# A change to a kernel

A Trainium2 kernel in raw Bass. Each change is traced through the code before it is run; then its result is given, and at the end why.

## The inputs

From the reference program:

~~~python
D_MODEL = 1024
BATCH = 1
SEQ = 1024
DEPTH = 1
CONV_WIDTH = D_MODEL
CONV_K = 3
N_Q_HEADS = 16
N_KV_HEADS = 4
HEAD_DIM = 64
ATTN_WIDTH = N_Q_HEADS * HEAD_DIM
KV_WIDTH = N_KV_HEADS * HEAD_DIM
WINDOW = 128
BLOCK = 128
N_BRANCHES = 2
EPS = 1e-6
NEG_INF = -1e30
IN_SIZES = (CONV_WIDTH, CONV_WIDTH, CONV_WIDTH, CONV_WIDTH,
            ATTN_WIDTH, KV_WIDTH, KV_WIDTH, ATTN_WIDTH,
            N_BRANCHES * D_MODEL)
IN_COLS = sum(IN_SIZES)
SPLIT_POINTS = tuple(int(c) for c in np.cumsum(IN_SIZES)[:-1])
N_MEM = 256
MIX_WIDTH = D_MODEL
POOL_WIDTH = MIX_WIDTH // 2
POOL_GROUPS = 4
POOL_GROUP_DIM = POOL_WIDTH // POOL_GROUPS
POOL_WINDOWS = (2, 4, 8, 16)
GLA_VALUE_WIDTH = MIX_WIDTH - POOL_WIDTH
GLA_KEY_WIDTH = GLA_VALUE_WIDTH // 2
GLA_HEADS = 4
GLA_DK = GLA_KEY_WIDTH // GLA_HEADS
GLA_DV = GLA_VALUE_WIDTH // GLA_HEADS
GLA_GATE_RANK = 16
GLA_GATE_NORMALIZER = 16.0
GLA_CHUNK = 64
OFF_Q = POOL_WIDTH
OFF_K = OFF_Q + GLA_KEY_WIDTH
XATTN_HEADS = 4
def setup_inputs(seed=0):
    out = dict(first_inputs(seed))
    for name, value in second_inputs(seed + 1).items():
        if name != "x":
            out[name + "_2"] = value
    return out
def setup_inputs(seed=0):
    import zlib
    import numpy as np
    out = dict(_drawn_inputs(seed))
    spreads = {}
    factors = {'q_norm_g': 8.0,
     'k_norm_g': 8.0,
     'sinks': 25.643,
     'gate_b': 8.0,
     'gk_b_2': 3.309,
     'gla_norm_w_2': 3.01,
     'norm_xattn_w_2': 8.0,
     'norm_mem_w_2': 7.201,
     'ffn_conv_b_2': 46.766,
     'norm_ffn_w_2': 8.0}
    for name, (base, spread) in spreads.items():
        noise = np.random.default_rng([zlib.crc32(name.encode()), seed]).standard_normal(out[name].shape)
        drawn = base * np.exp(spread * noise) if base else spread * noise
        out[name] = __import__('jax').numpy.asarray(drawn.astype(out[name].dtype))
    for name, factor in factors.items():
        out[name] = (out[name] * factor).astype(out[name].dtype)
    return out
~~~

## The kernel

This version passes the check below. Parts that the changes do not touch are left out, as marked.

~~~python
from contextlib import ExitStack
import concourse.bass as bass
from concourse import mybir
F32 = mybir.dt.float32
F32R = mybir.dt.float32r
U32 = mybir.dt.uint32
ALU = mybir.AluOpType
ACT = mybir.ActivationFunctionType
AX_X = mybir.AxisListType.X
P = 128
D = 1024
S = 1024
KT = D // P
HALF = 512
NB = S // P
EPS = 1e-6
NEG = -1e30
V_C, B_C, C_C, Z_C, Q_C, K_C, V_A, Z_A, G_A, G_B = 0, 8, 16, 24, 32, 40, 42, 44, 52, 60
HEADS, KV, DH = 16, 4, 64
MEM = 256
POOL_WINDOWS = (2, 4, 8, 16)
CHUNK = 64
XHEADS, XD = 4, 256
# ... lines 24 to 32 stand in the diff
T_WO = T_YA + 16
T_P = T_WO + 8
T_GL = T_P + 4
T_QK = T_GL + 1
T_V = T_QK + 4
T_R = T_V + 4
# ... lines 39 to 66 left out
class Tally:
    def __init__(self, eng, sem):
        self.eng, self.sem, self.base, self.n, self.i, self.per = eng, sem, 0, 0, None, 0
# ... lines 70 to 72 left out
    def add(self, ins):
        self.n += 1
        ins.then_inc(self.sem, 1)
    def link(self, ins):
        self.add(ins)
        self.eng.wait_ge(self.sem, self.value())
# ... lines 79 to 85 left out
def hybrid_then_mixer_kernel(nc, x, norm_g, w_in, conv_w, q_norm_g, k_norm_g, sinks, w_conv_out, w_attn_out,
# ... lines 87 to 91 left out
    with ctx:
        def sem(name):
            return ctx.enter_context(nc.semaphore(name))
        BIG = KT * S * 4
# ... lines 96 to 99 left out
        A, B, C, DD, E = (base0 + n * BIG for n in range(5))
        WRING = base0 + 5 * BIG
        def at(name, shape, dtype, offset):
            size = 4
            for n in shape[1:]:
                size *= n
            assert offset + size <= end0, (name, offset + size - end0)
            return nc.alloc_sbuf_tensor_at(name, shape, dtype, offset=offset)
# ... lines 108 to 112 left out
        def keep(name, shape, dtype):
            t = at(name, shape, dtype, top[0])
            size = 4
            for n in shape[1:]:
                size *= n
            top[0] += (size + 31) // 32 * 32
            return t
        R = keep("R", [P, S], F32)
        ident = keep("ident", [P, P], F32)
        ones = keep("ones", [P, P], F32)
        head_ones = keep("head_ones", [P, P], F32)
# ... lines 124 to 130 stand in the diff
        gcols = keep("gcols", [P, 2], F32)
        gkq = keep("gkq", [P, 1], F32)
        eps = keep("eps", [P, 1], F32)
        idle_act = keep("idle_act", [P, 8], F32)
        idle_dve = keep("idle_dve", [P, 8], F32)
        holds = [0]
        rq = keep("rq", [P, NB, 2, 4, 2], F32)
        small = keep("small", [P, 7, 2, 4], F32)
# ... lines 139 to 148 left out
        TMP = top[0]
# ... lines 150 to 152 left out
        vraw = at("vraw", [P, 2, S], F32, TMP)
# ... lines 154 to 157 left out
        cv = at("cv", [P, S + 2], F32, TMP + 4 * S)
        zt = at("zt", [P, S], F32, E + 24576)
        th = at("th", [P, S], F32, E + 28672)
        h1 = at("h1", [P, HALF], F32, TMP + 8 * S + 32)
        xhi = at("xhi", [P, KT, S], F32R, A)
        xlo = at("xlo", [P, KT, S], F32R, B)
        xraw = at("xraw", [P, NB, D], F32, C)
        xt32 = at("xt32", [P, KT, S], F32, E)
# ... lines 166 to 178 stand in the diff
        qhd = [at(f"q_hi_twice{n}", [P, 4 * P], F32R, E + 20480 + 2048 * n) for n in range(2)]
        qlo = [at(f"qlo{n}", [P, 4 * P], F32R, TMP + 8 * S + 32 + 2048 * n) for n in range(2)]
        ohi = at("ohi", [P, KT, S], F32R, DD)
        olo = at("olo", [P, KT, S], F32R, E)
        yc32 = at("yc32", [P, KT, S], F32, E)
# ... lines 184 to 242 left out
        HB = NB // 2
# ... lines 244 to 249 left out
        def ps(n):
            return bank[n // 2][:, n % 2, :]
# ... lines 252 to 259 left out
        s_acc = sem("acc_ready")
        s_free = sem("acc_free")
        s_pt = sem("params_transposed")
        s_pcol = sem("pcol_ready")
# ... lines 264 to 275 left out
        s_r = sem("r_ready")
        s_dve = sem("dve_order")
        s_ksq = sem("k_squares")
        s_kms = sem("k_mean_square")
        s_krs = sem("k_root")
        s_kn = sem("k_normed")
        s_khi = sem("k_hi")
# ... lines 283 to 290 stand in the diff
        s_phi = sem("unit_hi")
        s_plo = sem("unit_lo")
        s_vlo = sem("v_lo")
        s_s = sem("scores_ready")
# ... lines 295 to 378 left out
        s_gfin_loaded = sem("gfin_loaded")
        s_out_squared = sem("out_squared")
        s_out_normed = [sem(f"out_normed{n}") for n in range(2)]
        s_out_inverse = sem("out_inverse")
# ... lines 383 to 391 stand in the diff
        spill = nc.dram_tensor("x_spill", [P, KT * S], F32).ap()
        spill_v = spill.rearrange("p (k s) -> p k s", k=KT)
        conv_spill = nc.dram_tensor("conv_spill", [P, KT * S], F32).ap().rearrange("p (k s) -> p k s", k=KT)
        vo_spill = nc.dram_tensor("mem_v_out_spill", [P, KT * KT * P], F32).ap()\
            .rearrange("p (f k n) -> p f k n", f=KT, k=KT)
        block = ctx.enter_context(nc.Block())
        def cut(start, n):
            return slice(start, start + n) if isinstance(start, int) else bass.ds(start, n)
        def first_block(b):
            return isinstance(b, int)
# ... lines 402 to 409 left out
        def _(sp):
            def load(t, slot, src):
                if not isinstance(t, int) or t >= 2:
                    sp.wait_ge(s_wlo, t - 1)
                k = src.shape[1]
                sp.dma_start(wraw[slot][:, 0:k, :], src).then_inc(s_w[slot], 16)
            def loads(t0, n, *srcs):
                m = len(srcs)
                with sp.Fori(0, n // m) as i:
                    for j, (w, c, step) in enumerate(srcs):
                        load(m * i + (t0 + j), (t0 + j) % 2, w[:, :, bass.ds(i * step + c, 1), :]
                             .rearrange("p k t n -> p k (t n)"))
            x_v = x[0].rearrange("(b p) d -> p b d", p=P)
            def load_x(n):
                b, c = slice(n // 2 * 4, n // 2 * 4 + 4), slice(n % 2 * HALF, (n % 2 + 1) * HALF)
                sp.dma_start(xraw[:, b, c], x_v[:, b, c]).then_inc(s_x[n], 16)
            load(0, 0, w1[:, :, K_C, :])
            load_x(0)
            load_x(1)
            load(1, 1, w1[:, :, K_C + 1, :])
            load_x(2)
            load_x(3)
# ... lines 432 to 440 stand in the diff
            loads(T_YA, 16, (w1, G_A, 1), (tiles(w_conv_out[0]), 0, 1))
            wo = tiles(w_out[0])
            loads(T_WO, 8, (wo, 0, 2), (wo, 1, 2))
            win2 = w_in_2[0]
# ... lines 445 to 490 left out
        def _(pool):
            built = Tally(pool, s_const)
            built.link(pool.memset(ident[:, :], 0.0))
            built.link(pool.affine_select(out=ident[:, :], in_=ident[:, :], compare_op=ALU.not_equal, fill=1.0,
                                          base=0, pattern=[[-1, P]], channel_multiplier=1))
            built.link(pool.memset(eps[:, :], EPS))
            built.link(pool.memset(ones[:, :], 1.0))
            built.link(pool.memset(head_ones[:, :], 0.0))
            built.link(pool.memset(half_sel[:, :], 0.0))
# ... lines 500 to 505 stand in the diff
            built.link(pool.affine_select(out=mask_rest[:, :], in_=mask_rest[:, :], compare_op=ALU.is_ge, fill=NEG,
                                          base=P, pattern=[[-1, 2 * P]], channel_multiplier=1))
            built.link(pool.memset(mask_first[:, 0:P], NEG))
            built.link(pool.tensor_copy(mask_first[:, P:2 * P], mask_rest[:, P:2 * P]))
            assert built.n == CONSTS
# ... lines 511 to 519 left out
            for dst, src in late:
                pool.dma_start(dst, src).then_inc(s_par2, 16)
# ... lines 522 to 530 left out
            pool.wait_ge(s_sf, KV)
# ... lines 532 to 544 left out
            pool.wait_ge(s_acc, 2 * T_YA)
# ... lines 546 to 549 left out
            pool.wait_ge(s_acc, 2 * T_WO)
# ... lines 551 to 558 left out
            pool.wait_ge(s_acc, 2 * T_P)
# ... lines 560 to 563 left out
            pool.wait_ge(s_acc, 2 * T_XQ)
# ... lines 565 to 577 left out
            pool.wait_ge(s_acc, 2 * T_LAST)
# ... lines 579 to 581 left out
        def _(pe):
            def each(sem, base):
                return lambda k, h: None if h else (sem, base + k + 1)
            def dense(t, slot, hi, lo, k_tiles=KT, ready=None, banks=None):
                pe.wait_ge(s_wlo, t + 1)
                for h in range(2):
                    if banks is CONV_BANKS and h == 1:
                        pe.wait_ge(s_free, 2 * t)
                    elif not isinstance(t, int) or t >= 2:
                        pe.wait_ge(s_free, 2 * t + (h - 3))
                    acc = ps(2 * slot + h if banks is None else banks[slot][h])
                    for k in range(k_tiles):
                        if ready is not None and ready(k, h) is not None:
                            pe.wait_ge(*ready(k, h))
                        xh, xl = hi[:, k, h * HALF:(h + 1) * HALF], lo[:, k, h * HALF:(h + 1) * HALF]
                        pe.matmul(acc, whi[slot][:, k, :], xh, start=(k == 0), stop=False)
                        pe.matmul(acc, whi[slot][:, k, :], xl, start=False, stop=False)
                        last = pe.matmul(acc, wlo[slot][:, k, :], xh, start=False, stop=(k == k_tiles - 1))
                    last.then_inc(s_acc, 1)
# ... lines 601 to 605 left out
            pe.wait_ge(s_const, CONSTS)
            pe.wait_ge(s_par1, 16)
            pe.transpose(ps(7)[:, 0:KT], rows[0:KT, 0, :], ident[0:KT, 0:KT]).then_inc(s_pt, 1)
            def ring_bank(user):
                at_ = ring.index(user)
                if at_ == 3:
                    pe.wait_ge(s_pcol, 1)
                if at_ >= 4:
                    before = ring[at_ - 4]
                    if before == "r0":
                        pe.wait_ge(s_r, 1)
# ... lines 617 to 635 left out
            def key_step(t, n):
# ... lines 637 to 643 left out
                if k == KT - 1:
                    last.then_inc(s_acc, 1)
# ... lines 646 to 655 left out
            pe.wait_ge(s_r, 1)
            pe.wait_ge(s_par, 16 * (N_PAR - 1))
            pe.wait_ge(s_par2, 16 * N_PAR2)
            pe.transpose(ps(6)[:, 0:ROWS0], rows[0:ROWS0, 0, :], ident[0:ROWS0, 0:ROWS0])
            for n in range(2):
# ... lines 661 to 696 stand in the diff
                if u:
                    pe.wait_ge(s_sf, u)
                keys = slice(b * P, (b + 2) * P)
                for hh in range(4):
                    o = ps(4 + hh // 2)[:, (hh % 2) * 2 * P:(hh % 2 + 1) * 2 * P]
                    pe.matmul(o, qhd[u % 2][:, hh * P:(hh + 1) * P], kst[:, g, keys], start=True, stop=False)
                    last = pe.matmul(o, qlo[u % 2][:, hh * P:(hh + 1) * P], kst[:, g, keys], start=False, stop=True)
# ... lines 704 to 713 left out
            def weigh(u):
                b, g = u // 4, u % 4
                pe.wait_ge(s_ptlo, u + 1)
                if u:
                    pe.wait_ge(s_od, u)
                for kb in range(2):
                    pe.matmul(ps(3), vst[:, b + kb, g, :], pthi[:, kb, :], start=(kb == 0), stop=False)
# ... lines 721 to 731 stand in the diff
            weigh(last_u - 3)
            dense(T_Z, T_Z % 2, xhi, xlo, banks=CONV_BANKS)
            turn(last_u - 1)
            weigh(last_u - 2)
            pe.wait_ge(s_sf, last_u)
            dense(T_Z + 1, (T_Z + 1) % 2, xhi, xlo, banks=Z_BANKS)
            weigh(last_u - 1)
            dense(T_Z + 2, T_Z % 2, xhi, xlo)
# ... lines 740 to 751 left out
            with pe.Fori(0, 4) as i:
                for j in range(2):
                    dense(2 * i + (T_WO + j), (T_WO + j) % 2, mhi, mlo,
                          ready=lambda k, h: (s_mlo, k + h + 1) if h == 0 or k == KT - 1 else None)
# ... lines 756 to 761 left out
            for h in range(2):
# ... lines 763 to 768 left out
                last.then_inc(s_acc, 1)
            pe.wait_ge(s_pw_loaded, 16)
            for g in range(4):
                for h in range(2):
                    n = 2 * g + h
                    pe.wait_ge(s_p_windows, g + 1)
                    if n == 0:
                        pe.wait_ge(s_r, 4)
# ... lines 777 to 853 left out
            def part(t, h, acc, hi, lo, sem, value):
# ... lines 855 to 1001 left out
            for n in FF_GROUPS:
# ... lines 1003 to 1014 left out
                with pe.Fori(0, 4) as i:
                    for j in range(2):
                        dense(2 * i + (t + j), (t + j) % 2, fhi, flo, k_tiles=n,
                              ready=lambda k, h, n=n, done=done: (s_ffn_lo, 2 * (done - n + k) + h + 1))
# ... lines 1019 to 1029 left out
            def last_steps(n, k0, k1):
# ... lines 1031 to 1039 left out
                if k1 == FF_GROUPS[-1]:
                    last.then_inc(s_acc, 2)
# ... lines 1042 to 1059 left out
        def _(act):
            def split(t, slot):
                act.wait_ge(s_w[slot], 16 * (t // 2 + 1))
                if t >= 2:
                    act.wait_ge(s_acc, 2 * (t - 1))
                n, m = 4 if T_W2P <= t < T_XQ else KT, 16 if t == T_GL else P
                act.activation(whi[slot][:, 0:n, 0:m], wraw[slot][:, 0:n, 0:m], ACT.Copy).then_inc(s_whi, 1)
            def split_at(i, m, t0):
                slot = t0 % 2
                act.wait_ge(s_w[slot], i * (8 * m) + 16 * (t0 // 2 + 1))
                act.wait_ge(s_acc, i * (2 * m) + 2 * (t0 - 1))
                act.activation(whi[slot][:, :, :], wraw[slot][:, :, :], ACT.Copy).then_inc(s_whi, 1)
# ... lines 1072 to 1077 left out
            def par(dst, src):
                act.dma_start(dst, src).then_inc(s_par if n_par[0] else s_par1, 16)
# ... lines 1080 to 1093 left out
            act.activation(pcol[:, 0:KT], ps(7)[:, 0:KT], ACT.Copy).then_inc(s_pcol, 1)
            act.wait_ge(s_pcol, 1)
            def x_square(b):
# ... lines 1097 to 1100 left out
                act.activation(sq[0][:, :], xraw[:, b, :], ACT.Square, accum_out=xss[:, b:b + 1]).then_inc(s_sq, 1)
            for n in range(2 * KT):
# ... lines 1103 to 1115 left out
                if n == KT + 3 or n == 2 * KT - 1:
                    b = n - KT - 3
                    act.wait_ge(s_sq, b + 4)
                    act.activation(xroot[:, b:b + 4], xss[:, b:b + 4], ACT.Sqrt, bias=eps[:, 0:1],
                                   scale=1.0 / D).then_inc(s_rs, 1)
            act.wait_ge(s_acc, 3)
            split(2, 0)
            for t in range(2):
                act.wait_ge(s_free, 3 + t)
                act.activation(rk[t][:, :], kraw[:, t, :], ACT.Square).then_inc(s_ksq, 1)
            split(3, 1)
# ... lines 1127 to 1167 stand in the diff
                               ACT.Copy, scale=0.0)
            def unit_hi(b, g):
                if not first_block(b) or g >= 2:
                    hold(act, s_s, 4 * b + (g - 1))
                cur = cut(b * P, P)
# ... lines 1173 to 1183 left out
            def turned_hi(u):
# ... lines 1185 to 1187 left out
                act.activation(pthi[:, :, :], bank[3][:, :, :], ACT.Copy).then_inc(s_pthi, 1)
            def keep_o(u, b, g):
                q = 64 * (g % 2)
                cur = cut(b * P, P)
                act.activation(q32[q:q + 64, g // 2, :, cur],
                               ps(3)[64 - q:P - q, :].rearrange("p (h n) -> p h n", h=4), ACT.Copy).then_inc(s_oc, 1)
            def attend(b):
                for g in range(KV):
                    u = 4 * b + g
                    if first_block(b):
                        split(T_CONV + g + 1, (T_CONV + g + 1) % 2)
# ... lines 1199 to 1209 stand in the diff
            attend(0)
            with act.Fori(1, NB) as b:
                attend(b)
            last_u = 4 * NB
# ... lines 1214 to 1224 left out
            for i in range(2):
                for jj in range(4):
# ... lines 1227 to 1235 left out
                    act.activation(zth[:, :], zraw[:, :], ACT.Tanh, scale=0.5).then_inc(s_zt, 1)
                    hold(act, s_zof, i * 4 + (jj + 1))
                    act.activation(ohi[:, bass.ds(i * 4 + jj, 1), :].rearrange("p a n -> p (a n)"), zo[:, :],
                                   ACT.Copy).then_inc(s_zhi, 1)
            def gates(i, t0, g0, n0):
                for h in range(2):
                    hold(act, s_free, i * 4 + (2 * t0 + h + 1))
                    act.activation(tv[:, h * HALF:(h + 1) * HALF], tv[:, h * HALF:(h + 1) * HALF], ACT.Tanh,
                                   scale=0.5, bias=hgb[:, bass.ds(i + g0, 1)]).then_inc(s_gt, 1)
# ... lines 1245 to 1248 left out
            for h in range(2):
                half = slice(h * HALF, (h + 1) * HALF)
                for f in range(KT):
                    act.wait_ge(s_conv_back[4 * h + f // 2], 16)
                    act.activation(ohi[:, f, half], yc32[:, f, half], ACT.Copy).then_inc(s_chi, 1)
# ... lines 1254 to 1263 left out
            def merged_hi(f, n, cols):
                act.wait_ge(s_mg, n)
                act.activation(mhi[:, f, cols], merged[:, f, cols], ACT.Copy).then_inc(s_mhi, 1)
# ... lines 1267 to 1271 left out
            def residual(n, t0, hi, g):
                with act.Fori(0, 4) as i:
                    for j in range(2):
# ... lines 1275 to 1277 left out
                        act.activation(hi[:, bass.ds(f, 1), :], resid[:, bass.ds(f, 1), :], ACT.Copy,
                                       scale=pcol[:, bass.ds(f + g, 1)]).then_inc(s_xhi, 1)
                        hold(act, s_sum, f + (8 * n - 1))
                        act.activation(sq[j][:, :].rearrange("p (a n) -> p a n", a=1), resid[:, bass.ds(f, 1), :],
                                       ACT.Square).then_inc(s_sq, 1)
# ... lines 1283 to 1286 left out
            def log_gates(m):
                for h in range(2):
# ... lines 1289 to 1292 left out
                    act.activation(ghalf[:, :], ghalf[:, :], ACT.Ln, bias=ones[:, 0:1]).then_inc(s_gate_ln, 1)
            def gate_exps(m):
# ... lines 1295 to 1298 left out
                for h in range(2):
# ... lines 1300 to 1303 left out
                    act.activation(ghalf[:, :], gsum[:, half], ACT.Exp, scale=1.0 / 16).then_inc(s_gk_exp, 1)
                    act.wait_ge(s_gk_used, n + 1)
                    act.activation(ghalf[:, :], gsum[:, half], ACT.Exp, scale=-1.0 / 16)
                    act.activation(gk[:, m, half], gk[:, m, half], ACT.Exp, scale=1.0 / 16).then_inc(s_gk_exp, 1)
# ... lines 1308 to 1324 left out
            def gla_copy(b):
# ... lines 1326 to 1329 left out
                act.activation(gket[b % 2][:, :], ps(2)[:, 0:2 * P], ACT.Copy).then_inc(s_gla_copied, 1)
# ... lines 1331 to 1341 left out
            def gla_root(b):
# ... lines 1343 to 1345 left out
                act.activation(groot[:, :], bank[2][:, 0, 2 * P:2 * P + 4], ACT.Sqrt, bias=eps[:, 0:1],
                               scale=1.0 / P).then_inc(s_gla_o_root, 1)
# ... lines 1348 to 1422 left out
            for c in range(4):
                act.wait_ge(s_mem_turned, c + 1)
                for f in range(2 * c, 2 * c + 2):
                    last = act.activation(mthi[:, f, :], ps(4 + c)[:, (f % 2) * MEM:(f % 2 + 1) * MEM], ACT.Copy,
                                          scale=pcol[:, PCOL["norm_mem_w_2"] + f:PCOL["norm_mem_w_2"] + f + 1])
# ... lines 1428 to 1431 left out
            def x_exps(u):
# ... lines 1433 to 1436 left out
                for a in range(2):
                    b = 2 * j + a
                    last = act.activation(xsx[j % 2][:, a, :], ps(4 + j % 2)[:, a * MEM:(a + 1) * MEM], ACT.Exp,
                                          bias=nm[j % 2][:, a:a + 1], scale=xpos[:, b:b + 1],
# ... lines 1441 to 1479 left out
            def result_root(h):
                blocks = slice(HB * h, HB * h + HB)
# ... lines 1482 to 1484 left out
            def result_norm(b):
                act.wait_ge(s_out_inverse, b // HB + 1)
                act.activation(y[:, b, :], y[:, b, :], ACT.Copy, scale=oinv[:, b:b + 1]).then_inc(s_out_normed[1], 1)
            root(3)
            t, done = T_FF, 0
            for n in FF_GROUPS:
                with act.Fori(0, n) as i:
# ... lines 1492 to 1496 left out
                    for h in range(2):
# ... lines 1498 to 1500 left out
                        act.activation(fhi[:, bass.ds(i, 1), h * HALF:(h + 1) * HALF]
                                       .rearrange("p a n -> p (a n)"), yv[:, h * HALF:(h + 1) * HALF],
                                       ACT.Copy).then_inc(s_ffn_hi, 1)
# ... lines 1504 to 1527 left out
        def _(dve):
            order = Tally(dve, s_dve)
            def split(t, slot):
                dve.wait_ge(s_whi, t + 1)
                n = 4 if isinstance(t, int) and T_W2P <= t < T_XQ else KT
                if isinstance(t, int) and t == T_GL:
                    dve.tensor_tensor(whi[slot][:, :, 16:32], wraw[slot][:, :, 0:16],
                                      whi[slot][:, :, 0:16].bitcast(F32), ALU.subtract).then_inc(s_wlo, 1)
                    return
                dve.tensor_tensor(wlo[slot][:, 0:n, :], wraw[slot][:, 0:n, :], whi[slot][:, 0:n, :].bitcast(F32),
                                  ALU.subtract).then_inc(s_wlo, 1)
            def evac(t, h, slot, dst, parts=(0, P), bank_at=None):
                dve.wait_ge(s_acc, 2 * t + (h + 1))
                lo, hi = parts
                acc = ps(2 * slot + h if bank_at is None else bank_at)
                ins = dve.tensor_tensor(dst, acc[lo:hi, :], R[lo:hi, h * HALF:(h + 1) * HALF], ALU.mult)
                return ins
# ... lines 1545 to 1550 left out
            def inverse(n):
                for h in range(2):
                    dve.wait_ge(s_rs, 2 * n + h + 1)
                    dve.reciprocal(R[:, h * HALF:(h + 1) * HALF], ps(4 + h)).then_inc(s_r, 1)
                dve.wait_ge(s_r, 2 * n + 2)
# ... lines 1556 to 1567 left out
            def first_diag(h):
                dve.wait_ge(s_rs, h + 1)
                blocks = slice(4 * h, 4 * h + 4)
                order.link(dve.reciprocal(xinv[:, blocks], xroot[:, blocks]))
                dve.tensor_tensor(xdiag[:, h, :, :], ident[:, :].rearrange("p (a n) -> p a n", a=1)
                                  .broadcast_to([P, 4, P]), xinv[:, blocks].rearrange("p (b a) -> p b a", a=1)
                                  .broadcast_to([P, 4, P]), ALU.mult).then_inc(s_sum, 4)
            def first_r(h):
                dve.wait_ge(s_ms, h + 1)
                dve.tensor_copy(R[:, h * HALF:(h + 1) * HALF], ps(4 + ring.index(f"r{h}") % 4)).then_inc(s_r, 1)
                dve.wait_ge(s_r, h + 1)
            def keys(t, h):
                dve.wait_ge(s_acc, 2 * h + t + 1)
                half = slice(h * HALF, (h + 1) * HALF)
                dve.tensor_tensor(kraw[:, t, half], ps(2 * t + h), R[:, half], ALU.mult).then_inc(s_free, 1)
# ... lines 1583 to 1590 left out
            keys(0, 0)
            keys(1, 0)
            first_diag(1)
            dve.wait_ge(s_par2, 16 * N_PAR2)
            order.link(dve.tensor_tensor(gkq[:, :], gcols[:, 0:1], gcols[:, 1:2], ALU.mult))
            split(2, 0)
# ... lines 1597 to 1640 stand in the diff
                dve.wait_ge(s_phi, 4 * b + (g + 1))
                dve.tensor_tensor(qlo[g % 2][q:q + 64, :].rearrange("p (h n) -> p h n", h=4), q32[q:q + 64, g // 2, :, cur],
                                  qhd[g % 2][q:q + 64, :].bitcast(F32).rearrange("p (h n) -> p h n", h=4),
                                  ALU.subtract).then_inc(s_plo, 1)
            def sum_o(u, b, g):
# ... lines 1646 to 1684 left out
            def conv_part(b, g):
# ... lines 1686 to 1688 left out
                dst = (tv, zt, zt, zt)[g]
                for h in range(2):
                    evac(t, h, 0, dst[:, hs[h]], bank_at=CONV_BANKS[g % 2][h]).then_inc(s_free, 1)
                dve.wait_ge(s_free, 8 * b + (2 * (T_CONV + g) + 2))
# ... lines 1693 to 1708 left out
            def attend(b):
                for g in range(KV):
                    u = 4 * b + g
                    split(u + (T_CONV + 1), (g + 1) % 2)
                    unit_lo(b, g)
                    if not first_block(b) or g >= 1:
                        normalise(u - 1, (g - 1) % 2)
                    if not first_block(b) or g >= 2:
# ... lines 1717 to 1725 stand in the diff
            attend(0)
            with dve.Fori(1, NB) as b:
                order.enter(b, 18, 1)
                attend(b)
# ... lines 1730 to 1746 left out
            for i in range(2):
                for jj in range(4):
# ... lines 1749 to 1762 left out
                    dve.tensor_tensor(olo[:, fs, :].rearrange("p a n -> p (a n)"), zo[:, :],
                                      ohi[:, fs, :].rearrange("p a n -> p (a n)").bitcast(F32),
                                      ALU.subtract).then_inc(s_zlo, 1)
            def branch(t0, n0, last):
                def merge(i, h):
                    dve.wait_ge(s_gt, i * 2 + (n0 + h + 1))
                    dve.wait_ge(s_acc, i * 4 + (2 * t0 + 2 + h + 1))
# ... lines 1770 to 1780 left out
                def gate_evac(i):
                    for h in range(2):
                        evac(2 * i + t0, h, t0 % 2, tv[:, h * HALF:(h + 1) * HALF]).then_inc(s_free, 1)
                def conv_lo(h):
                    half = slice(h * HALF, (h + 1) * HALF)
                    for f in range(KT):
                        dve.wait_ge(s_chi, KT * h + f + 1)
                        dve.tensor_tensor(olo[:, f, half], yc32[:, f, half], ohi[:, f, half].bitcast(F32),
                                          ALU.subtract).then_inc(s_clo, 1)
# ... lines 1790 to 1823 left out
            def residual(n, t0, hi, lo, g):
                with dve.Fori(0, 4) as i:
                    for j in range(2):
# ... lines 1827 to 1830 left out
                        for h in range(2):
                            dve.wait_ge(s_acc, 2 * t + (h + 1))
# ... lines 1833 to 1837 left out
            dve.wait_ge(s_late, LATE_CONSTS)
            order.link(dve.memset(stats[:, :], 0.0))
            inverse(1)
            for g, w in enumerate(POOL_WINDOWS):
                t, slot = T_P + g, (T_P + g) % 2
                for h in range(2):
                    evac(t, h, slot, pool32[:, g, h * HALF:(h + 1) * HALF]).then_inc(s_free, 1)
# ... lines 1845 to 1847 left out
                while step < w:
                    dst = bufs[0][:, :]
# ... lines 1850 to 1912 left out
            for n in range(T_QK + 1, T_W2P - 1):
                dst = qk32[:, n - T_QK, :] if n < T_V else gv32[:, n - T_V, :] if n < T_R else r32[:, n - T_R, :]
# ... lines 1915 to 2169 left out
            def result_sum(h):
                blocks = slice(HB * h, HB * h + HB)
                dve.tensor_reduce(osum[:, blocks], osq[:, blocks, :], AX_X, ALU.add).then_inc(s_out_summed, 1)
            def result_inverse(h):
                blocks = slice(HB * h, HB * h + HB)
# ... lines 2175 to 2227 left out
~~~

## The check

Each version is built for the chip and then run in the instruction-level simulator with its race detector on. The run must end, and the outputs must be finite and agree with the reference within bounds. A version can fail by a data race, a semaphore race, a deadlock, NaN or inf, wrong values, a read of memory that it has not written, or a refusal by the build. The simulator fills memory that was never written with NaN and refuses most reads of bytes that still belong to an earlier tile.

## Change 1, to the kernel above

~~~diff
--- before.py
+++ after.py
@@ -24,9 +24,10 @@
 FF = 2816
 FF_TILES = FF // P
 FF_GROUPS = (8, 8, 6)
-T_KV = 0
-T_Q = T_KV + 4
-T_CONV = T_Q + 8
+Q_TILES = (2, 3, 4, 5, 6, 7, 10, 11)
+SUMS_BEHIND = (4, 4, 5, 6, 8, 9, 11, 12)
+V_TILES = (8, 9)
+T_CONV = 12
 T_Z = T_CONV + 32
 T_YB = T_Z + 8
 T_YA = T_YB + 16
@@ -124,7 +125,7 @@
         mask_rest = keep("mask_rest", [P, 2 * P], F32)
         late = top[0]
         mask_first = keep("mask_first", [P, 2 * P], F32)
-        half_sel = keep("half_sel", [P, 30], F32)
+        sel_r = keep("half_select", [P, 30], F32R)
         pcol = keep("pcol", [P, PCOLS], F32)
         hgb = keep("hgb", [P, 16], F32)
         sink = keep("sink", [P, HEADS], F32)
@@ -166,13 +167,17 @@
         xdiag = at("x_diag", [P, 2, 4, P], F32, TMP + 4 * S)
         xss, xroot, xinv = (at(name, [P, NB], F32, TMP + 13824 + 32 * n)
                             for n, name in enumerate(("x_square_sums", "x_root", "x_inverse")))
+        xinv2 = at("x_inverse_square", [P, NB], F32, TMP + 13824 + 96)
+        half_sel = at("half_sel", [P, 30], F32, TMP + 13824 + 128)
         q32 = at("q32", [P, 2, 4, S], F32, C)
-        sqq = at("sqq", [P, 2, 4, S], F32, E)
+        qsq = [at(f"q_squares{n}", [P, S], F32, E + 4096 + 4096 * n) for n in range(2)]
+        qsq_lo = [at(f"q_squares_lo{n}", [P, S], F32R, E + 4096 + 4096 * n) for n in range(2)]
+        qsq_hi = [at(f"q_squares_hi{n}", [P, S], F32R, E + 12288 + 4096 * n) for n in range(2)]
+        qsum = at("q_sums", [8, S], F32, E + 28672)
         kst = at("k_stacked", [P, KV, P + S], F32R, DD)
         vst = at("v_stacked", [P, NB + 1, KV, P], F32R, DD + 18432)
         kraw = at("kraw", [P, 2, S], F32, DD + 18432)
         rk = [at("rk0", [P, S], F32, DD + 26624), at("rk1", [P, S], F32, TMP + 8 * S)]
-        sq16 = at("sq16", [16, S], F32, TMP + 8 * S)
         Sx = [at(f"Sx{n}", [P, 4, 2 * P], F32, E + 4096 + 4096 * n) for n in range(2)]
         pthi = at("pthi", [P, 2, 4 * P], F32R, E + 12288)
         ptlo = at("ptlo", [P, 2, 4 * P], F32R, E + 16384)
@@ -283,8 +288,11 @@
         s_klo = sem("k_lo")
         s_qsq = sem("q_squares")
         s_qms = sem("q_mean_square")
-        s_q16 = sem("q_sums_copied")
-        s_q16t = sem("q_sums_turned")
+        s_qsq_hi = sem("q_squares_hi")
+        s_qsq_lo = sem("q_squares_lo")
+        s_qsum = sem("q_sums_copied")
+        s_qsum_t = sem("q_sums_turned")
+        s_qvar = sem("q_sums_scaled")
         s_qrs = sem("q_root")
         s_vt = sem("v_transposed")
         s_v = sem("v_ready")
@@ -383,9 +391,11 @@
         s_out_summed = sem("out_summed")
         s_out_root = sem("out_root")
         CONV_BANKS = ((0, 1), (2, 1))
+        V_BANKS = (4, 5, 4, 5)
+        SUM_BANKS = (4, 6)
         Z_BANKS = ((0, 1), (2, 4))
         ring = list(range(15)) + ["r0", 15, "r1"]
-        CONSTS, LATE_CONSTS = 15, 19
+        CONSTS, LATE_CONSTS = 16, 19
         def tiles(w):
             return w.rearrange("(k p) (t n) -> p k t n", p=P, n=P)
         w1 = tiles(w_in[0])
@@ -432,9 +442,9 @@
             for f in range(KT):
                 sp.wait_ge(s_xc, f + 5)
                 sp.dma_start(spill_v[:, f, :], xt32[:, f, :]).then_inc(s_spill, 16)
-            load(2, 0, w1[:, :, V_A, :])
-            load(3, 1, w1[:, :, V_A + 1, :])
-            loads(T_Q, 8, (w1, Q_C, 2), (w1, Q_C + 1, 2))
+            for t in range(2, T_CONV):
+                c = Q_C + Q_TILES.index(t) if t in Q_TILES else V_A + t - V_TILES[0]
+                load(t, t % 2, w1[:, :, c, :])
             loads(T_CONV, 32, (w1, V_C, 1), (w1, C_C, 1), (w1, B_C, 1), (w1, Z_C, 1))
             loads(T_Z, 8, (w1, Z_A, 2), (w1, Z_A + 1, 2))
             loads(T_YB, 16, (w1, G_B, 1), (tiles(w_attn_out[0]), 0, 1))
@@ -500,6 +510,7 @@
             for h in range(2):
                 built.link(pool.memset(head_ones[64 * h:64 * h + 64, 64 * h:64 * h + 64], 1.0))
                 built.link(pool.memset(half_sel[64 * h:64 * h + 64, 14 + h:15 + h], 1.0))
+            built.link(pool.tensor_copy(sel_r[:, :], half_sel[:, :]))
             built.link(pool.memset(mask_rest[:, :], 0.0))
             built.link(pool.affine_select(out=mask_rest[:, :], in_=mask_rest[:, :], compare_op=ALU.is_gt, fill=NEG,
                                           base=0, pattern=[[1, 2 * P]], channel_multiplier=-1))
@@ -661,36 +672,53 @@
                 m = 4 * FF_TILES
                 last = pe.transpose(ps(7)[:, n * m:(n + 1) * m], rows[0:m, 1 + n, :], ident[0:m, 0:m])
             last.then_inc(s_pt, 1)
-            dense(2, 0, xhi, xlo, ready=lambda k, h: (s_free, 3) if h and k == 0 else None)
-            dense(3, 1, xhi, xlo)
-            pe.wait_ge(s_ksq, 2)
-            pe.wait_ge(s_r, 2)
-            pe.wait_ge(s_pcol, 2)
-            for n in range(4):
-                pe.matmul(ps(4 + n), head_ones[:, :], rk[n // 2][:, (n % 2) * HALF:(n % 2 + 1) * HALF],
-                          start=True, stop=True).then_inc(s_kms, 1)
-            with pe.Fori(0, 4) as i:
-                for j in range(2):
-                    dense(2 * i + (T_Q + j), (T_Q + j) % 2, xhi, xlo)
-            pe.wait_ge(s_qsq, 8)
-            pe.wait_ge(s_free, 2 * T_CONV)
-            for h in range(2):
-                for j in range(8):
-                    last = pe.matmul(ps(h)[0:16, :], half_sel[:, 14 - 2 * j:30 - 2 * j],
-                                     sqq[:, j // 4, j % 4, h * HALF:(h + 1) * HALF], start=(j == 0), stop=(j == 7))
+            def key_sums():
+                pe.wait_ge(s_ksq, 2)
+                pe.wait_ge(s_r, 2)
+                pe.wait_ge(s_pcol, 2)
+                for n in range(4):
+                    pe.matmul(ps(4 + n), head_ones[:, :], rk[n // 2][:, (n % 2) * HALF:(n % 2 + 1) * HALF],
+                              start=True, stop=True).then_inc(s_kms, 1)
+            def query_sums(n):
+                m = n % 4
+                pe.wait_ge(s_qsq_lo, n + 1)
+                if n == 0:
+                    pe.wait_ge(s_krs, 4)
+                if n == 4:
+                    pe.wait_ge(s_qsum, 2)
+                for h in range(2):
+                    for part in (qsq_hi, qsq_lo):
+                        last = pe.matmul(ps(6 + h)[0:8, :], sel_r[:, 14 - 2 * m:22 - 2 * m],
+                                         part[n % 2][:, h * HALF:(h + 1) * HALF],
+                                         start=(m == 0 and part is qsq_hi), stop=(m == 3 and part is qsq_lo))
                 last.then_inc(s_qms, 1)
-            pe.wait_ge(s_krs, 4)
-            for c in range(4):
+            def turn_sums(i):
+                pe.wait_ge(s_qsum, 2 * i + 2)
+                for b in range(NB):
+                    last = pe.transpose(ps(SUM_BANKS[i])[:, b * 8:(b + 1) * 8], qsum[:, b * P:(b + 1) * P],
+                                        ident[0:8, 0:8])
+                last.then_inc(s_qsum_t, 1)
+            def turn_v(c):
                 for n in range(4):
                     b, f = 2 * c + n // 2, n % 2
-                    last = pe.transpose(ps(4 + c)[:, n * P:(n + 1) * P], vraw[:, f, b * P:(b + 1) * P], ident[:, :])
+                    last = pe.transpose(ps(V_BANKS[c])[:, n * P:(n + 1) * P], vraw[:, f, b * P:(b + 1) * P], ident[:, :])
                 last.then_inc(s_vt, 1)
-            pe.wait_ge(s_q16, 2)
-            for b in range(NB):
-                last = pe.transpose(ps(3)[:, b * 16:(b + 1) * 16], sq16[:, b * P:(b + 1) * P], ident[0:16, 0:16])
-            last.then_inc(s_q16t, 1)
-            pe.wait_ge(s_klo, 4)
-            pe.wait_ge(s_vlo, 4)
+            dense(2, 0, xhi, xlo, ready=lambda k, h: (s_free, 3) if h and k == 0 else None)
+            key_sums()
+            for t in range(3, T_CONV):
+                dense(t, t % 2, xhi, xlo)
+                for n in range(8):
+                    if t == SUMS_BEHIND[n]:
+                        query_sums(n)
+                if t == 7:
+                    turn_sums(0)
+                if t == 10:
+                    pe.wait_ge(s_qvar, 1)
+                    for c in range(2):
+                        turn_v(c)
+            for c in range(2, 4):
+                pe.wait_ge(s_vlo, c - 1)
+                turn_v(c)
             def scores(u):
                 b, g = u // 4, u % 4
                 pe.wait_ge(s_plo, u + 1)
@@ -721,11 +749,19 @@
                     last = pe.matmul(ps(3), vst[:, b + kb, g, :], ptlo[:, kb, :], start=False, stop=(kb == 1))
                 last.then_inc(s_o, 1)
             for u in range(4 * NB):
+                if u == 2:
+                    pe.wait_ge(s_qvar, 2)
                 if u >= 2:
                     turn(u - 2)
                 if u >= 3:
                     weigh(u - 3)
                 dense(u + T_CONV, u % 2, xhi, xlo, banks=CONV_BANKS)
+                if u == 0:
+                    query_sums(7)
+                    pe.wait_ge(s_klo, 4)
+                    pe.wait_ge(s_vlo, 4)
+                if u == 1:
+                    turn_sums(1)
                 scores(u)
             last_u = 4 * NB
             turn(last_u - 2)
@@ -1127,41 +1163,68 @@
             act.wait_ge(s_pt, 2)
             act.activation(pcol[:, KT:ROWS0], ps(6)[:, KT:ROWS0], ACT.Copy)
             act.activation(pcol[:, ROWS0:PCOLS], ps(7)[:, 0:PCOLS - ROWS0], ACT.Copy).then_inc(s_pcol, 1)
-            split(4, 0)
             act.wait_ge(s_spill, 16 * KT)
-            for n in range(4):
-                act.wait_ge(s_kms, n + 1)
-                act.activation(rk[n // 2][:, (n % 2) * HALF:(n % 2 + 1) * HALF], ps(4 + n), ACT.Sqrt,
-                               bias=eps[:, 0:1], scale=1.0 / DH).then_inc(s_krs, 1)
-            for n in range(8):
-                i, q, j = n // 4, 64 * (n % 4 // 2), n % 2
-                split(T_Q + n + 1, (T_Q + n + 1) % 2)
-                act.wait_ge(s_free, 2 * (T_Q + n + 1))
-                act.activation(sqq[q:q + 64, i, 2 * j:2 * j + 2, :], q32[q:q + 64, i, 2 * j:2 * j + 2, :],
-                               ACT.Square).then_inc(s_qsq, 1)
-                if n % 2 == 0:
-                    half = n % 4 // 2
-                    act.wait_ge(s_kn, n // 2 + 1)
-                    for p in range(2):
-                        last = act.activation(
-                            kst[64 * p:64 * p + 64, 2 * i + p, P + half * HALF:P + (half + 1) * HALF],
-                            kraw[64 * p:64 * p + 64, i, half * HALF:(half + 1) * HALF], ACT.Copy)
-                    last.then_inc(s_khi, 1)
-            zeros = ident[:, :].rearrange("p (a n) -> p a n", a=1).broadcast_to([P, KV, P])
-            act.activation(kst[:, :, 0:P], zeros, ACT.Copy, scale=0.0)
-            for h in range(2):
-                act.wait_ge(s_qms, h + 1)
-                act.activation(sq16[:, h * HALF:(h + 1) * HALF], ps(h)[0:16, :], ACT.Copy).then_inc(s_q16, 1)
-            act.wait_ge(s_klo, 4)
-            act.wait_ge(s_vt, 1)
-            act.activation(vst[:, 0, :, :], zeros, ACT.Copy, scale=0.0)
-            for c in range(4):
+            def q_square(n, h):
+                t = Q_TILES[n]
+                act.wait_ge(s_acc, 2 * t + h + 1)
+                if n >= 2:
+                    act.wait_ge(s_qms, n - 1)
+                act.activation(qsq[n % 2][:, h * HALF:(h + 1) * HALF], ps(2 * (t % 2) + h), ACT.Square)\
+                    .then_inc(s_qsq, 1)
+            def q_square_hi(n):
+                act.wait_ge(s_qsq, 2 * n + 2)
+                act.activation(qsq_hi[n % 2][:, :], qsq[n % 2][:, :], ACT.Copy).then_inc(s_qsq_hi, 1)
+            def q_sum(i):
+                act.wait_ge(s_qms, 4 * i + 4)
+                if i:
+                    act.wait_ge(s_qsum_t, i)
+                for h in range(2):
+                    act.activation(qsum[:, h * HALF:(h + 1) * HALF], ps(6 + h)[0:8, :], ACT.Copy).then_inc(s_qsum, 1)
+            def key_hi(m):
+                i, half = m // 2, m % 2
+                act.wait_ge(s_kn, m + 1)
+                for p in range(2):
+                    last = act.activation(
+                        kst[64 * p:64 * p + 64, 2 * i + p, P + half * HALF:P + (half + 1) * HALF],
+                        kraw[64 * p:64 * p + 64, i, half * HALF:(half + 1) * HALF], ACT.Copy)
+                last.then_inc(s_khi, 1)
+            def query_root(i):
+                act.wait_ge(s_qvar, i + 1)
+                part = rq[:, :, i, :, :].rearrange("p b h s -> p b (h s)")
+                act.activation(part, part, ACT.Sqrt, bias=eps[:, 0:1], scale=1.0 / DH).then_inc(s_qrs, 1)
+            def value_hi(c):
                 act.wait_ge(s_vt, c + 1)
                 act.activation(vst[:, 1 + 2 * c:3 + 2 * c, :, 0:DH],
-                               ps(4 + c).rearrange("p (b g n) -> p b g n", b=2, g=KV), ACT.Copy).then_inc(s_v, 1)
-            act.wait_ge(s_q16t, 1)
-            act.activation(rq[:, :, :, :, :].rearrange("p b g h s -> p (b g h s)"), ps(3)[:, 0:P], ACT.Sqrt,
-                           bias=eps[:, 0:1], scale=1.0 / DH).then_inc(s_qrs, 1)
+                               ps(V_BANKS[c]).rearrange("p (b g n) -> p b g n", b=2, g=KV), ACT.Copy).then_inc(s_v, 1)
+            zeros = ident[:, :].rearrange("p (a n) -> p a n", a=1).broadcast_to([P, KV, P])
+            for t in range(2, T_CONV):
+                if t in Q_TILES:
+                    for h in range(2):
+                        q_square(Q_TILES.index(t), h)
+                if t + 2 <= T_CONV:
+                    split(t + 2, t % 2)
+                if t in Q_TILES:
+                    q_square_hi(Q_TILES.index(t))
+                if t == 2:
+                    for n in range(4):
+                        act.wait_ge(s_kms, n + 1)
+                        act.activation(rk[n // 2][:, (n % 2) * HALF:(n % 2 + 1) * HALF], ps(4 + n), ACT.Sqrt,
+                                       bias=eps[:, 0:1], scale=1.0 / DH).then_inc(s_krs, 1)
+                if 3 <= t <= 6:
+                    key_hi(t - 3)
+                if t == 7:
+                    q_sum(0)
+                    act.activation(kst[:, :, 0:P], zeros, ACT.Copy, scale=0.0)
+                if t == 8:
+                    query_root(0)
+                if t == 9:
+                    act.wait_ge(s_klo, 4)
+                    act.activation(vst[:, 0, :, :], zeros, ACT.Copy, scale=0.0)
+                if t == 10:
+                    for c in range(2):
+                        value_hi(c)
+            for c in range(2, 4):
+                value_hi(c)
             for n in range(2):
                 rows_off = slice(64 - 64 * n, P - 64 * n)
                 act.activation(qlo[n][rows_off, :].rearrange("p (h n) -> p h n", h=4), zeros[rows_off, :, :],
@@ -1199,11 +1262,15 @@
                     else:
                         split_at(b, 4, T_CONV + g + 1)
                     unit_hi(b, g)
+                    if first_block(b) and g == 0:
+                        q_sum(1)
                     if not first_block(b) or g >= 2:
                         turned_hi(u - 2)
                     if not first_block(b) or g >= 3:
                         keep_o(u - 3, b if g == 3 else b - 1, (g - 3) % 4)
                     exps(u, g % 2)
+                    if first_block(b) and g == 1:
+                        query_root(1)
                     if g == 3:
                         act.wait_ge(s_free, 8 * b + (2 * T_CONV + 8))
                         act.activation(th[:, :], zt[:, :], ACT.Tanh, scale=0.5).then_inc(s_ct, 1)
@@ -1597,44 +1664,77 @@
             first_r(1)
             keys(0, 1)
             keys(1, 1)
+            order.link(dve.tensor_tensor(xinv2[:, :], xinv[:, :], xinv[:, :], ALU.mult))
+            split(3, 1)
             dve.wait_ge(s_pcol, 2)
             order.link(dve.tensor_scalar(hgb[:, :], pcol[:, PCOL["gate_b"]:PCOL["gate_b"] + 16], 0.5, None, ALU.mult))
-            for t in range(2, 4):
-                split(t + 1, (t + 1) % 2)
-                for h in range(2):
-                    evac(t, h, t % 2, vraw[:, t % 2, h * HALF:(h + 1) * HALF]).then_inc(s_free, 1)
-            dve.wait_ge(s_krs, 4)
-            for n in range(8):
-                t, slot, i, half = T_Q + n, (T_Q + n) % 2, n // 4, n % 4 // 2
-                split(t + 1, 1 - slot)
-                cols = slice(half * HALF, (half + 1) * HALF)
-                keys = slice(P + half * HALF, P + (half + 1) * HALF)
-                if n % 2 == 0:
-                    order.link(dve.reciprocal(rk[i][:, cols], rk[i][:, cols]))
-                    dve.scalar_tensor_tensor(out=kraw[:, i, cols], in0=kraw[:, i, cols], scalar=gkq[:, 0:1],
-                                             in1=rk[i][:, cols], op0=ALU.mult, op1=ALU.mult).then_inc(s_kn, 1)
-                else:
-                    dve.wait_ge(s_khi, n // 2 + 1)
-                    for p in range(2):
-                        last = dve.tensor_tensor(kst[64 - 64 * p:P - 64 * p, 2 * i + p, keys],
-                                                 kraw[64 * p:64 * p + 64, i, cols],
-                                                 kst[64 * p:64 * p + 64, 2 * i + p, keys].bitcast(F32), ALU.subtract)
-                    last.then_inc(s_klo, 1)
-                q, j = 64 * half, n % 2
-                for h in range(2):
-                    for s in range(2):
-                        dst = q32[q:q + 64, i, 2 * j + s, h * HALF:(h + 1) * HALF]
-                        ins = evac(t, h, slot, dst, (64 * s, 64 * s + 64))
-                    ins.then_inc(s_free, 1)
-            for c in range(4):
+            def q_evac(n, h):
+                t, i, q, j = Q_TILES[n], n // 4, 64 * (n % 4 // 2), n % 2
+                dve.wait_ge(s_qsq, 2 * n + h + 1)
+                for s in range(2):
+                    ins = evac(t, h, t % 2, q32[q:q + 64, i, 2 * j + s, h * HALF:(h + 1) * HALF], (64 * s, 64 * s + 64))
+                ins.then_inc(s_free, 1)
+            def key_norm(m):
+                i, cols = m // 2, slice(m % 2 * HALF, (m % 2 + 1) * HALF)
+                order.link(dve.reciprocal(rk[i][:, cols], rk[i][:, cols]))
+                dve.scalar_tensor_tensor(out=kraw[:, i, cols], in0=kraw[:, i, cols], scalar=gkq[:, 0:1],
+                                         in1=rk[i][:, cols], op0=ALU.mult, op1=ALU.mult).then_inc(s_kn, 1)
+            def key_lo(m):
+                i, cols = m // 2, slice(m % 2 * HALF, (m % 2 + 1) * HALF)
+                keys = slice(P + m % 2 * HALF, P + (m % 2 + 1) * HALF)
+                dve.wait_ge(s_khi, m + 1)
+                for p in range(2):
+                    last = dve.tensor_tensor(kst[64 - 64 * p:P - 64 * p, 2 * i + p, keys],
+                                             kraw[64 * p:64 * p + 64, i, cols],
+                                             kst[64 * p:64 * p + 64, 2 * i + p, keys].bitcast(F32), ALU.subtract)
+                last.then_inc(s_klo, 1)
+            def q_square_lo(n):
+                dve.wait_ge(s_qsq_hi, n + 1)
+                dve.tensor_tensor(qsq_lo[n % 2][:, :], qsq[n % 2][:, :], qsq_hi[n % 2][:, :].bitcast(F32),
+                                  ALU.subtract).then_inc(s_qsq_lo, 1)
+            def query_var(i):
+                dve.wait_ge(s_qsum_t, i + 1)
+                sums_i = ps(SUM_BANKS[i])[:, 0:NB * 8].rearrange("p (b s h) -> p b h s", b=NB, s=2)
+                for s in range(2):
+                    last = dve.tensor_tensor(rq[:, :, i, :, s], sums_i[:, :, :, s],
+                                             xinv2[:, :].rearrange("p (b a) -> p b a", a=1).broadcast_to([P, NB, 4]),
+                                             ALU.mult)
+                last.then_inc(s_qvar, 1)
+            def query_inverse(i):
+                dve.wait_ge(s_qrs, i + 1)
+                part = rq[:, :, i, :, :].rearrange("p b h s -> p b (h s)")
+                order.link(dve.reciprocal(part, part))
+                order.link(dve.tensor_scalar(part, part, float(DH) ** -0.5, None, ALU.mult))
+            def value_lo(c):
                 dve.wait_ge(s_v, c + 1)
                 blocks = vst[:, 1 + 2 * c:3 + 2 * c, :, :]
-                dve.tensor_tensor(blocks[:, :, :, DH:P], ps(4 + c).rearrange("p (b g n) -> p b g n", b=2, g=KV),
+                dve.tensor_tensor(blocks[:, :, :, DH:P], ps(V_BANKS[c]).rearrange("p (b g n) -> p b g n", b=2, g=KV),
                                   blocks[:, :, :, 0:DH].bitcast(F32), ALU.subtract).then_inc(s_vlo, 1)
-            dve.wait_ge(s_qrs, 1)
-            rq_flat = rq[:, :, :, :, :].rearrange("p b g h s -> p (b g h s)")
-            order.link(dve.reciprocal(rq_flat, rq_flat))
-            order.link(dve.tensor_scalar(rq_flat, rq_flat, float(DH) ** -0.5, None, ALU.mult))
+            for t in range(2, T_CONV):
+                for h in range(2):
+                    if t in Q_TILES:
+                        q_evac(Q_TILES.index(t), h)
+                    else:
+                        evac(t, h, t % 2, vraw[:, t - V_TILES[0], h * HALF:(h + 1) * HALF]).then_inc(s_free, 1)
+                if t + 2 <= T_CONV:
+                    split(t + 2, t % 2)
+                if t in Q_TILES:
+                    q_square_lo(Q_TILES.index(t))
+                if t == 3:
+                    dve.wait_ge(s_krs, 4)
+                if 4 <= t <= 7:
+                    key_lo(t - 4)
+                if 3 <= t <= 6:
+                    key_norm(t - 3)
+                if t == 8:
+                    query_var(0)
+                if t == 9:
+                    query_inverse(0)
+                if t == 10:
+                    for c in range(2):
+                        value_lo(c)
+            for c in range(2, 4):
+                value_lo(c)
             def unit_lo(b, g):
                 cur = cut(b * P, P)
                 q = 64 * (g % 2)
@@ -1717,9 +1817,13 @@
                         turned_lo(u - 2)
                     if not first_block(b) or g >= 3:
                         sum_o(u - 3, b if g == 3 else b - 1, (g - 3) % 4)
+                    if first_block(b) and g == 1:
+                        query_var(1)
                     load_rq(b, g, g % 2)
                     maxima(b, g, g % 2)
                     conv_part(b, g)
+                    if first_block(b) and g == 1:
+                        query_inverse(1)
             dve.wait_ge(s_vt, 4)
             dve.memset(cv[:, 0:2], 0.0).then_inc(s_zlo, 1)
             dve.wait_ge(s_zlo, 1)
~~~

### Trace

1. Inventory, in diff order.
- Constants: `T_KV` and `T_Q` go. `Q_TILES`, `SUMS_BEHIND` and `V_TILES` come. `T_CONV` stays 12.
- `sel_r` (F32R) takes `half_sel`'s kept slot. `half_sel` and `xinv2` move above `TMP + 13824`.
- `sqq` and `sq16` go. `qsq`, `qsq_lo`, `qsq_hi` and `qsum` come, in E.
- Semaphores `s_qsq_hi`, `s_qsq_lo`, `s_qsum`, `s_qsum_t` and `s_qvar` come. `V_BANKS` and `SUM_BANKS` come; `CONSTS` becomes 16.
- SP loads tiles 2..11 singly. Pool adds one copy.
- PE gets `key_sums`, `query_sums`, `turn_sums` and `turn_v`, and the first conv trips get extra work.
- ACT squares q straight from PSUM, and DVE evacuates after it. The query sums are scaled by `xinv2`. Two helpers each on ACT and DVE run inside `attend(0)`.

2. Do the constants count to 16? Six come before the loop (`ident` twice, `eps`, `ones`, `head_ones`, `half_sel`), four in it, then the copy, three for `mask_rest` and two for `mask_first`: 16. The late constants are awaited on a separate semaphore, `s_late`; their construction is left out.

3. Space in E. `qsq`/`qsq_lo` fill 4096..12288, `qsq_hi` 12288..20480 and `qsum` 28672..32768. `vst` is 18432 bytes from DD+18432, so it ends at E+4096, just below `qsq`. The old `xt32` there is protected by `act.wait_ge(s_spill, 16 * KT)` ahead of the first square. `Sx` shares 4096..12288 and is used in the attention units; `query_sums(7)` precedes `scores(0)` on PE, whose increment the scores' consumer needs. `th` shares `qsum`: its write waits for `s_free` 32, which needs `dense(15)`, behind `turn_sums(1)` on PE. Small tiles near `TMP + 13824` have neighbours in left-out lines, so nothing is concluded about them.

4. Weight pipeline. Both engines split 2 and 3 beforehand, then `split(t + 2, t % 2)` for t=2..10 gives 4..12, and `attend(0)` starts at 13. ACT's split(4) waits for `s_acc` 6, the end of dense(2). SP load(4) waits for `s_wlo` 3. No tile is skipped or doubled.

5. PSUM hand-off of q tiles. For tile 2 ACT waits for `s_acc` 5 and reads bank 0; DVE waits for `s_qsq` 1 and reads the same bank; then `s_free` reaches 5, which dense(4) half 0 awaits. ACT and DVE are never together on one bank here. The tile 11 halves follow the same formula, with `s_qsq` 15 and 16.

6. Does the square ring cycle into a deadlock? `q_square(2)` (tile 4) waits for `s_qms` 1, produced after dense(4) by `query_sums(0)`, which needs `s_qsq_lo` 1 from tile 2. At t=4 `query_sums(1)` needs `s_qsq_lo` 2, from DVE trip 3. The middle one, n=4 at t=8, needs `s_qsum` 2, from ACT trip 7. The last, n=7 at u=0, needs `s_qsq_lo` 8, from trip 11. Each source lies behind an earlier dense, so this drains.

7. Arithmetic and layout. `sel_r[:, 14 - 2 * m:22 - 2 * m]` sends half s to row 2m+s, within 0..7. With m = 2·half + j the row is 4·half + (2j+s). `query_var` reads `(b s h)` with s=2, so s is the half and h the slot 2j+s, matching `rq[:, :, i, :, s]`. Raw squares times `xinv2` equal squares after R. It has one PSUM input, which is legal on VectorE.

8. Key path. `key_norm(m)` on trip m+3 feeds `key_hi(m)`, then `key_lo(m)` on trip m+4. Zeroing `vst` block 0, over `kraw`, waits for `s_klo` 4. Both orders hold.

9. Removed waits. The old PE code had `pe.wait_ge(s_free, 2 * T_CONV)` ahead of the v transposes, so every `vraw` evacuation preceded them. Now v is tiles 8 and 9 and the first transposes run at t=10. What orders those reads?
- Writer: DVE trip 9, `evac(t, h, t % 2, vraw[:, t - V_TILES[0], ...]).then_inc(s_free, 1)`. Tile t half h brings `s_free` to 2t+h+1: tile 8 gives 17 and 18, tile 9 gives 19 and 20.
- Reader: `turn_v(0)` transposes `vraw[:, f, b * P:(b + 1) * P]` with f=0,1 and b=0,1; `turn_v(1)` has b=2,3. So both read columns 0..511 of `vraw[:, 1]`, needing `s_free` 19.

10. PE's waits up to that point. dense(10) half 0 waits for `s_free` 20-3=17, half 1 for 18. It also waits for `s_wlo` 11, which is `split(10)`, issued in DVE trip 8. `pe.wait_ge(s_qvar, 1)` is `query_var(0)`, also in DVE trip 8, before trip 9's evacuations. `query_sums(5)` at t=9 waits for `s_qsq_lo` 6, from DVE trip 7. `turn_sums(0)` waits for `s_qsum` 2, from ACT trip 7. No t=10 query sum exists, since `SUMS_BEHIND` holds no 10.

11. Could something indirect supply 19? dense(11) half 0 waits for 19 and half 1 for 20, but it is issued after `turn_v(0)` and `turn_v(1)`. DVE could stand between `query_var(0)` and tile 9's evacuation while PE finishes dense(10) and reads `vraw[:, 1]`. The architecture page of the Trainium skill says engines run in parallel and synchronize only through semaphores. The suspicion does not close: this read has no order after its write.

12. Is it likely to give stale data? dense(10) is 48 matmuls of 512 columns, so the evacuation normally lands first. The fault is the missing order, which a race detector can report even when the values are right. For c=2,3 the order exists through dense(11)'s wait for 20.

13. Remaining places. `V_BANKS` reuse: `turn_v(2)` waits for `s_vlo` 1, after ACT's and DVE's reads of bank 4; `turn_v(3)` waits for 2. Bank 6 for `turn_sums(1)` waits for `s_qsum` 4, and `turn(0)` at u=2 waits for `s_qvar` 2. `query_inverse(1)` precedes units g=2,3. Its two extra `order` links lie in `attend(0)`, before `order.enter(b, 18, 1)`, whose body is left out.

14. Weighing. No printed line shows a deadlock, a layout error or an illegal operand. The forecast is a data race on `vraw[:, 1, 0:512]`, between DVE's tile 9 half 0 evacuation and PE's `turn_v(0)` and `turn_v(1)` at t=10. The remaining doubt is whether the detector credits a semaphore value higher than the one awaited.

Verdict before the run: it fails with a data race (chance of passing: 13 in 100).

### Result

The version failed with a data race.

~~~text
RaceCondition: Single-core race (core 0)
READ(vraw_85) without proper synchronization with prior op WRITE(vraw_85) which is DVE instruction #103, but this READ is only synchronized with DVE instructions through #102.
Prior Instruction I-11504 : DVE TensorTensor wait:S[acc_ready]>=19 out=[dt.float32@vraw_85_set+1024:[[2048, 128], [1, 512]]] in=[dt.float32@bank1_set:[[1024, 128], [1, 512]], dt.float32@R_55_set:[[1024, 128], [1, 512]]] op=AluOpType.mult  update:S[acc_free]++1
Current Instruction I-1909 :  PE Matmult out=[dt.float32@bank2_set+128:[[1024, 128], [1, 128]]] in=[dt.float32@ident_56_set:[[128, 128], [1, 128]], dt.float32@vraw_85_set+1024:[[2048, 128], [1, 128]]] start_tensor_calc=True stop_tensor_calc=True is_transpose=True tile_size=(128, 128) tile_position=(0, 0) 
~~~

## Trying a fix

Steps 9 to 11 found this: the message's DVE instruction #103 is tile 9 half 0's `evac` after `acc_ready` 19, and PE's `vraw` transpose in `turn_v(0)` is ordered only through #102. PE needs `s_free` 19 before both transposes; `turn_v(2)` and `turn_v(3)` already have 20.

~~~diff
--- before.py
+++ after.py
@@ -715,4 +715,5 @@
                 if t == 10:
                     pe.wait_ge(s_qvar, 1)
+                    pe.wait_ge(s_free, 2 * V_TILES[1] + 1)
                     for c in range(2):
                         turn_v(c)
~~~

The wait for 19 puts tile 9's first half evacuation ahead of every read of columns 0..511 in `turn_v(0)` and `turn_v(1)`. No cycle arises: that evacuation needs only `dense(9)`, already issued on PE, and earlier DVE work. The increment to 20 follows 19 on DVE, so the count is sound. A later fault may have been hidden, likeliest an overlap of `xinv2` or `half_sel` with left-out tiles. Passing is favoured. Chance of passing: 83 in 100.

The patched version passed the check.

The run confirms that waiting for `s_free` 19 ends the race and that no second fault lay behind it in this check; the patched version was not run on a chip. The patch cures the fault. It gives up one possible overlap: the f=0 transposes, which need only tile 8, now also wait for tile 9's first half.

## Why change 1 failed

The deciding rule is in the Trainium skill's architecture page: engines run in parallel and synchronize only through semaphores. Before the change, `pe.wait_ge(s_free, 2 * T_CONV)` stood ahead of all the v transposes and covered every evacuation into `vraw`. On a chip the read could take whatever the slice held before tile 9's values, if DVE lags; not run.

The trace in hindsight. The forecast before the run was right, and steps 9 to 11 decided it: their counts hold when recounted.

Step 1 says that `xinv2` moves; only `half_sel` does, and `xinv2` is new. The result settles step 14's doubt about what the detector credits: it credits DVE only through #102. Step 12's "normally lands first" is a timing guess that no run on a chip shows. Steps 2, 3 and 13 left the late constants, the small tiles' neighbours and the body of `order.enter` to left-out lines. The patched version changes none of these and passes.

To carry over. When a change drops a blanket wait, moves a consumer ahead of it or moves a write that it covered, recount which increments its remaining waits cover against the last write of every slice it reads, here 18 awaited against 19 needed.
